# A change to a kernel

A Trainium2 kernel in raw Bass. Each change is traced through the code before it is run; then its result is given, and at the end why.

## The inputs

From the reference program:

~~~python
D_MODEL = 1024
BATCH = 1
SEQ = 1024
DEPTH = 1
CONV_CH = D_MODEL // 2
CONV_WIDTH = 31
DA_HEADS = 4
DA_HEAD_DIM = 64
DA_V_DIM = 2 * DA_HEAD_DIM
ATTN_W = DA_HEADS * DA_V_DIM
N_BRANCH = 2
COL_CONV = 2 * CONV_CH
COL_Q = DA_HEADS * 2 * DA_HEAD_DIM
COL_K = DA_HEADS * 2 * DA_HEAD_DIM
COL_V = ATTN_W
COL_GATE = N_BRANCH * D_MODEL
IN_COLS = COL_CONV + COL_Q + COL_K + COL_V + COL_GATE
N_GROUPS = 4
EXPERTS_PER_GROUP = 8
N_EXPERTS = N_GROUPS * EXPERTS_PER_GROUP
TOP_K_IN_GROUP = 2
D_EXPERT = D_MODEL // 2
Q_BLOCK = 128
ROW_BLOCK = 128
EPS = 1e-6
HEAD_DIM = 64
RWKV_HEADS = 4
RWKV_N = 64
RWKV_W = RWKV_HEADS * RWKV_N
RWKV_DECAY_RANK = 64
RWKV_AAA_RANK = 64
RWKV_GATE_RANK = 128
RWKV_LN_EPS = 64e-5
MLSTM_HEADS = 4
MLSTM_DV = 64
MLSTM_DK = 32
MLSTM_W = MLSTM_HEADS * MLSTM_DV
MLSTM_CONV = 4
MLSTM_CHUNK = 64
GATE_SOFTCAP = 15.0
SWA_Q_HEADS = 4
SWA_KV_HEADS = 2
SWA_WINDOW = 128
SWA_W = SWA_Q_HEADS * HEAD_DIM
SWA_KV_W = SWA_KV_HEADS * HEAD_DIM
FOX_HEADS = 4
def setup_inputs(seed=0):
    out = dict(first_inputs(seed))
    for name, value in second_inputs(seed + 1).items():
        if name != "x":
            out[name + "_2"] = value
    return out
def setup_inputs(seed=0):
    import zlib
    import numpy as np
    out = dict(_drawn_inputs(seed))
    spreads = {}
    factors = {'lambda_q1': 3.038,
     'b_router_group': 3.118,
     'b_router_expert': 3.335,
     'rwkv_w_up_2': 4.029,
     'rwkv_ln_b_2': 6.377,
     'mlstm_conv_b_2': 4.361,
     'mlstm_b_i_2': 8.0,
     'swa_sinks_2': 42.885,
     'ffn_conv_b_2': 5.223}
    for name, (base, spread) in spreads.items():
        noise = np.random.default_rng([zlib.crc32(name.encode()), seed]).standard_normal(out[name].shape)
        drawn = base * np.exp(spread * noise) if base else spread * noise
        out[name] = jnp.asarray(drawn.astype(out[name].dtype))
    for name, factor in factors.items():
        out[name] = (out[name] * factor).astype(out[name].dtype)
    return out
~~~

## The kernel

This version passes the check below. Parts that the changes do not touch are left out, as marked.

~~~python
import math
from contextlib import ExitStack
import numpy as np
import concourse.bass as bass
from concourse import mybir
F32 = mybir.dt.float32
F32R = mybir.dt.float32r
I32 = mybir.dt.int32
U32 = mybir.dt.uint32
ACT = mybir.ActivationFunctionType
ALU = mybir.AluOpType
AX = mybir.AxisListType.X
P = 128
S = 1024
D = 1024
# ... lines 16 to 22 left out
HEADS, HD, VD = 4, 64, 128
# ... lines 24 to 28 left out
ROWS = 2 * S + EXPERTS * P
# ... lines 30 to 109 left out
    def sem(self, name):
        self.sems.append(self.nc.alloc_semaphore(name))
        return self.sems[-1]
# ... lines 113 to 124 left out
        tile, row, _ = self.vplaces[name]
# ... lines 126 to 128 left out
def load_vectors(K, x, x_dram):
# ... lines 130 to 135 left out
    with ExitStack() as scope, nc.Block() as block:
        rows = K.sb(scope, "vector_rows", [P, tiles, P])
# ... lines 138 to 154 left out
        def _(sp):
            sp.dma_start(K.tables["shape_consts"][:], A["shape_consts"]).then_inc(const_landed, 16)
            for j, name in enumerate(("lambda_q1", "lambda_q2", "lambda_k1", "lambda_k2")):
                sp.dma_start(lam4[:, j, :], A[name].to_broadcast([P, HD])).then_inc(lam_landed, 16)
            sp.wait_ge(zeroed, 1)
            for dst, src in sources:
                sp.dma_start(dst, src).then_inc(landed, 16)
        @block.tensor
        def _(pe):
            pe.wait_ge(const_landed, 16)
            pe.wait_ge(landed, 16 * len(sources))
            for t in range(tiles):
                mm = nc.tensor.transpose(K.ps[:, 0, t * P:(t + 1) * P], rows[:, t, :], K.const("ident"))
            mm.then_inc(turned, 1)
        @block.vector
        def _(dve):
            nc.vector.memset(rows[:], 0.0).then_inc(zeroed, 1)
# ... lines 172 to 185 left out
        def _(act):
            for h in range(2):
                half = slice(h * NT // 2, (h + 1) * NT // 2)
                act.dma_start(x[:, half, :], x_dram.rearrange("(t p) d -> p t d", p=P)[:, half, :]).then_inc(x_landed[h], 16)
            act.wait_ge(const_landed, 16)
            for dst, name in ((K.ident_r, "ident"), (K.causal_r, "causal"), (K.causal_t_r, "causal_t")):
                nc.scalar.activation(dst[:], K.const(name), ACT.Copy)
            act.wait_ge(lam_dot, 1)
            nc.scalar.activation(exps[:], dots[:], ACT.Exp).then_inc(lam_exp, 1)
    return x_landed
def norm_and_turn(K, tag, x, gain, hi, lo, room, landed=None, keep=None):
# ... lines 197 to 199 left out
    with ExitStack() as scope, nc.Block() as block:
# ... lines 201 to 208 left out
            def _(sp):
                sp.dma_start(keep.rearrange("(t p) d -> p t d", p=P), x[:]).then_inc(x_kept, 16)
                sp.wait_ge(x_kept, 16)
        @block.scalar
        def _(act):
# ... lines 214 to 223 left out
            def scale(t, b):
                act.wait_ge(turned, t + 1)
                act.sem_inc(begun, 1)
                nc.scalar.activation(xn[:, b, :], x[:, t, :], ACT.Copy, scale=rstd[:, bass.ds(t, 1)]).then_inc(scaled, 1)
            def round_off(t, b):
                act.wait_ge(gained, t + 3)
                act.sem_inc(begun, 1)
                nc.scalar.activation(hi[:, :, bass.ds(t * P, P)], whole[:, b], ACT.Copy).then_inc(rounded, 1)
# ... lines 232 to 264 left out
        def _(pe):
            pe.sem_inc(turned, 2)
            with pe.Fori(0, NT // 2) as i:
                for b in range(2):
                    pe.wait_ge(scaled, i * 2 + (b + 1))
                    pe.wait_ge(gained, i * 2 + (b + 1))
                    for k in range(KT):
                        mm = nc.tensor.transpose(K.ps[:, 2 * b + k // 4, (k % 4) * P:(k % 4 + 1) * P],
                                                 xn[:, b, k * P:(k + 1) * P], K.const("ident"))
                    mm.then_inc(turned, 1)
def project_columns(K, tag, weight, h_hi, h_lo, units, slabs, gates=None, vector=None, stores=None, beside=None):
# ... lines 276 to 283 left out
    SLOTS = 4
    stored = [K.sem(f"{tag}_stored{b}") for b in range(SLOTS)] if stores else []
    with ExitStack() as scope, nc.Block() as block:
# ... lines 287 to 293 left out
        def _(sp):
            for n, pieces in enumerate(pieces_of):
                if n >= 2:
                    sp.wait_ge(split, n - 1)
                for col, m, at in pieces:
                    if n < U:
                        sp.dma_start(w[:, n % 2].rearrange("p (k n) -> p k n", k=KT)[:, :, at:at + m], w_in[:, :, col:col + m],
                                     allow_slow_non_contiguous=True).then_inc(landed[n % 2], 16)
                    else:
                        sp.dma_start(w[:, n % 2, at:at + m], w_in[:, (n - U) % KT, col:col + m]).then_inc(landed[n % 2], 16)
# ... lines 304 to 341 left out
        def _(act):
# ... lines 343 to 345 left out
            def fill(n):
# ... lines 347 to 350 left out
                nc.scalar.activation(w_hi[:, n % 2, 0:sizes[n]], w[:, n % 2, 0:sizes[n]], ACT.Copy).then_inc(rounded, 1)
            def keep(dst, bank, func, scale, targets):
                if targets is None:
# ... lines 354 to 356 left out
                slot = sent[0] % SLOTS
                if in_slot[slot]:
                    act.wait_ge(stored[slot], in_slot[slot])
                staged = stage[:, slot, 0:bank.shape[1]]
# ... lines 361 to 364 left out
                for target, rows in targets:
                    act.dma_start(target, staged[rows]).then_inc(stored[slot], 16)
                    in_slot[slot] += 16
            fill(0)
            fill(1)
            for u, (_, out, scale, func, wait) in enumerate(units):
                if wait is not None:
# ... lines 372 to 379 left out
            for s, (_, out) in enumerate(slabs):
# ... lines 381 to 387 left out
                for t in range(NT):
# ... lines 389 to 392 left out
                    keep(out and out(t), K.ps[:, t, 0:widths[s]], ACT.Copy, 1.0, stores.get((U + s, t)))
                fill(U + s * KT + KT + 1)
            for slot, count in enumerate(in_slot):
                if count:
                    act.wait_ge(stored[slot], count)
        @block.gpsimd
        def _(pool):
            for n, m in enumerate(sizes):
                pool.wait_ge(rounded, n + 1)
                nc.gpsimd.tensor_tensor(w_lo[:, n % 2, 0:m], w[:, n % 2, 0:m], w_hi[:, n % 2, 0:m].bitcast(F32), ALU.subtract) \
                    .then_inc(split, 1)
        @block.vector
        def _(dve):
            if vector is not None:
# ... lines 407 to 417 left out
def project_and_convolve(K, h_hi, h_lo, conv, qkv, room):
# ... lines 419 to 426 left out
    units = []
    for c in range(CT):
        units.append(([(c * P, P, 0)], tokens(y[:, c, :], PAD), 1.0, ACT.Copy, None))
        units.append(([(CONV_CH + c * P, P, 0)], tokens(gate[:, c % 2, :]), 1.0, ACT.Sigmoid,
# ... lines 431 to 444 left out
    project_columns(K, "p", K.A["w_in"], h_hi, h_lo, units, slabs, vector=convolve)
# ... lines 446 to 482 left out
        def _(act):
            for c in range(CT):
                act.wait_ge(centred, c + 1)
                nc.scalar.activation(sq[:, c, :], conv[:, c, :], ACT.Square).then_inc(squared, 1)
            act.wait_ge(ready, 1)
            nc.scalar.activation(rstd[:], rstd[:], ACT.Sqrt).then_inc(rooted, 1)
            for c in range(CT):
                act.wait_ge(whitened, c + 1)
                nc.scalar.activation(conv[:, c, :], conv[:, c, :], ACT.Silu,
                                     scale=K.vec("conv_ln_g", c), bias=K.vec("conv_ln_b", c)).then_inc(opened, 1)
        @block.sync
        def _(sp):
            for c in range(CT):
                sp.wait_ge(opened, c + 1)
                sp.dma_start(kept[c * P:(c + 1) * P], conv[:, c, :]).then_inc(saved, 16)
def group_norm_and_turn(K, tag, src, groups, gain, dst, gate=None, saved=None):
# ... lines 499 to 503 left out
    with ExitStack() as scope, nc.Block() as block:
# ... lines 505 to 508 left out
        if saved is not None:
            @block.sync
            def _(sp):
                sp.wait_ge(*saved)
        @block.scalar
        def _(act):
            with act.Fori(0, NT // 2) as i:
                for b in range(2):
                    act.wait_ge(summed, i * 2 + (b + 1))
                    nc.scalar.activation(sq[:, b, :], src[:, i * 2 + b, :], ACT.Square).then_inc(squared, 1)
            act.wait_ge(meaned, 1)
            nc.scalar.activation(rstd[:], ss[:], ACT.Sqrt).then_inc(rooted, 1)
        @block.vector
        def _(dve):
# ... lines 523 to 555 left out
            if gate is not None:
# ... lines 557 to 569 left out
def part_rows(K, tag, jobs, slots=None):
    nc = K.nc
    rounded, split = K.sem(f"{tag}_rounded"), K.sem(f"{tag}_split")
    with ExitStack() as scope, nc.Block() as block:
# ... lines 574 to 577 left out
        def _(act):
            for n, (src, _, _) in enumerate(jobs):
                if n >= count:
                    act.wait_ge(stored[n % count], 32 * (n // count))
                nc.scalar.activation(hi[0:src.shape[0], n % count, :], src, ACT.Copy).then_inc(rounded, 1)
        @block.vector
        def _(dve):
            for n, (src, _, _) in enumerate(jobs):
                m = src.shape[0]
                dve.wait_ge(rounded, n + 1)
                nc.vector.tensor_tensor(lo[0:m, n % count, :], src, hi[0:m, n % count, :].bitcast(F32), ALU.subtract).then_inc(split, 1)
        @block.sync
        def _(sp):
            for n, (src, to_hi, to_lo) in enumerate(jobs):
                sp.wait_ge(split, n + 1)
                sp.dma_start(to_hi, hi[0:src.shape[0], n % count, :].bitcast(F32)).then_inc(stored[n % count], 16)
                sp.dma_start(to_lo, lo[0:src.shape[0], n % count, :].bitcast(F32)).then_inc(stored[n % count], 16)
            for b in range(count):
                sp.wait_ge(stored[b], 32 * len(range(b, len(jobs), count)))
CHUNKS = [(half, j, max(half * HALF, j * P), (half + 1) * HALF - max(half * HALF, j * P))
          for half in range(2) for j in range(4 * (half + 1))]
def soft_attention(K, tag, q_tiles, k_tiles, values, v_col, dv, o, o_col, paired, exps_room, turned_room, decay=None):
# ... lines 600 to 606 stand in the diff
            for j0 in range(0, t + 1, 4):
                counts[x] += 1
                chunks.append((u, x, j0, min(4, t + 1 - j0), counts[x]))
            last_chunk[u, x] = len(chunks), counts[x]
    kept = [K.sem(f"{tag}_kept{x}") for x in range(outs)]
    k_made, q_made, k_split, q_split, filled, scored, peaked, exped, combined, turned, weighed, finished = (K.sem(f"{tag}_{n}") for n in
        ("k_made", "q_made", "k_split", "q_split", "filled", "scored", "peaked", "exped", "combined", "turned", "weighed", "finished"))
    decay_landed = K.sem(f"{tag}_decay_landed") if decay is not None else None
    with ExitStack() as scope, nc.Block() as block:
        q1 = K.sb(scope, f"{tag}_q1", [P, 4, S], F32R)
        k1 = K.sb(scope, f"{tag}_k1", [P, 4, S], F32R)
        k2 = K.sb(scope, f"{tag}_k2", [P, 4, S], F32R)
        q2 = q1 if decay is None else K.sb(scope, f"{tag}_q2", [P, 4, S], F32R)
        low = K.sb(scope, f"{tag}_low", [P, 2, NT])
        mass = K.sb(scope, f"{tag}_mass", [P, 2, NT])
        share = K.sb(scope, f"{tag}_share", [P, 2, NT])
        factor = K.sb(scope, f"{tag}_factor", [P, NT])
        def own(x):
            return slice(x * HD, (x + 1) * HD)
        def other(x):
            return own(1 - x)
        def score_bank(x, n):
            return K.ps[:, 2 * x:2 * x + 2, :].rearrange("p b n -> p (b n)")[:, 0:n]
        def out_bank(u):
            return K.ps[:, 6 + u % 2, 0:outs * dv]
        def exps_of(u, x):
            return exps_room[u % 2][x][:, 0:units[u][1] + 1, :]
        def slot(i, x):
# ... lines 635 to 652 stand in the diff
            mm = nc.tensor.matmul
            def scores(u, x):
# ... lines 655 to 660 stand in the diff
                        pe.wait_ge(decay_landed, 32 * i + 32)
                if u:
                    pe.wait_ge(exped, 2 * (u - 1) + x + 1)
                n, queries = (t + 1) * P, slice(t * P, (t + 1) * P)
                bank = score_bank(x, n)
                for b in range(0, n, HALF):
                    keys = slice(b, min(b + HALF, n))
                    mm(bank[:, keys], q1[:, slot(i, x), queries], k1[:, slot(i, x), keys], start=True, stop=False)
                    mm(bank[:, keys], q2[:, slot(i, x), queries], k2[:, slot(i, x), keys], start=False, stop=(keys.stop < n))
                mm(bank[:, n - P:n], K.ident_r[:], K.causal_r[:], start=False, stop=True).then_inc(scored, 1)
            def turn_weights(u):
                for c, (of, x, j0, count, _) in enumerate(chunks):
                    if of != u:
                        continue
                    if paired:
# ... lines 676 to 684 left out
            def weigh(u):
                i, t = units[u]
                if u >= 2:
                    pe.wait_ge(finished, u - 1)
                for x in range(outs):
                    pe.wait_ge(kept[x], last_chunk[u, x][1])
                    col = v_col + (i if paired else 2 * i + x) * dv
# ... lines 692 to 697 left out
            for u, (i, t) in enumerate(units):
                if u + 1 < len(units):
                    scores(u + 1, 1)
                if u + 2 < len(units):
                    scores(u + 2, 0)
                turn_weights(u)
                if u:
                    weigh(u - 1)
# ... lines 706 to 718 stand in the diff
                if u >= 2:
                    act.wait_ge(turned, last_chunk[u - 2, 0 if paired else x][0])
                nc.scalar.activation(exps_of(u, x), score_bank(x, (t + 1) * P).rearrange("p (j n) -> p j n", n=P), ACT.Exp, bias=low[:, x, t:t + 1],
                                     accum_out=mass[:, x, t:t + 1]).then_inc(exped, 1)
            def keep_turned(u):
                for c, (of, x, j0, count, _) in enumerate(chunks):
                    if of != u or x:
                        continue
                    act.wait_ge(turned, c + 1)
                    if u >= 2:
                        act.wait_ge(weighed, u - 1)
# ... lines 730 to 736 stand in the diff
                if u + 1 < len(units):
# ... lines 738 to 749 stand in the diff
                for c, (of, x, j0, count, _) in enumerate(chunks):
                    if of != u or not x:
                        continue
                    dve.wait_ge(turned, c + 1)
                    if u >= 2:
# ... lines 755 to 757 left out
            def peaks(u, x):
                i, t = units[u]
                dve.wait_ge(scored, 2 * u + x + 1)
                nc.vector.tensor_reduce(low[:, x, t:t + 1], score_bank(x, (t + 1) * P), AX, ALU.max, negate=True).then_inc(peaked, 1)
            def combine(u):
                i, t = units[u]
# ... lines 764 to 766 left out
                if paired:
# ... lines 768 to 771 left out
            def finish(u):
                i, t = units[u]
                dve.wait_ge(weighed, u + 1)
                place = o[:, t, o_col + i * outs * dv:o_col + (i + 1) * outs * dv]
                nc.vector.tensor_tensor(place.rearrange("p (x n) -> p x n", x=outs), out_bank(u).rearrange("p (x n) -> p x n", x=outs),
                                        share[:, 0:outs, t].unsqueeze(2).to_broadcast([P, outs, dv]), ALU.mult).then_inc(finished, 1)
            def fill(dst, value):
                ones = K.const("ones")[0:HD, 0:1].to_broadcast([HD, S])
                for n in range(4):
                    nc.vector.tensor_scalar(dst[other(n % 2), n, :], ones, value, None, ALU.mult)
            fill(k2, 0.0)
            if decay is not None:
                fill(q2, 1.0)
# ... lines 785 to 804 stand in the diff
def merge_branches(K, h_hi, h_lo, conv, conv_kept, oT, merged):
    nc, A = K.nc, K.A
    w_in = A["w_in"].rearrange("o (k p) n -> p (o k) n", p=P)
    branches = [(A["w_conv_out"].rearrange("o (k p) n -> p (o k) n", p=P), conv, 0, CT),
                (A["w_attn_out"].rearrange("o (k p) n -> p (o k) n", p=P), oT, CT, HEADS)]
    landed = [K.sem(f"m_landed{b}") for b in range(2)]
# ... lines 811 to 814 left out
    with ExitStack() as scope, nc.Block() as block:
# ... lines 816 to 859 left out
        def _(act):
            def fill(c, g):
                act.wait_ge(landed[g], c * 16 + 16)
                nc.scalar.activation(w_hi[:, g], w[:, g], ACT.Copy).then_inc(rounded, 1)
# ... lines 864 to 878 left out
        def _(dve):
            def fill(n, g):
                dve.wait_ge(rounded, n + 1)
                nc.vector.tensor_tensor(w_lo[:, g], w[:, g], w_hi[:, g].bitcast(F32), ALU.subtract).then_inc(split, 1)
# ... lines 883 to 898 left out
def norm_and_route(K, x, rows, logits):
# ... lines 900 to 905 left out
    with ExitStack() as scope, nc.Block() as block:
# ... lines 907 to 913 left out
        def _(sp):
# ... lines 915 to 919 left out
            for t in range(NT):
                sp.wait_ge(scaled, t + 1)
                sp.dma_start(rows[t * P:(t + 1) * P, :], h2[:, t % 2, :]).then_inc(stored[t % 2], 16)
# ... lines 923 to 925 left out
        def _(act):
# ... lines 927 to 929 left out
            with act.Fori(0, NT // 2) as i:
                for b in range(2):
                    act.wait_ge(turned, i * 2 + (b + 3))
                    act.wait_ge(routed, i * 2 + (b + 1))
                    nc.scalar.activation(h2T[:, b], K.ps[:, 2 * b:2 * b + 2, :].rearrange("p c (k n) -> p (c k) n", n=P),
                                         ACT.Copy).then_inc(kept, 1)
# ... lines 936 to 988 left out
class ExpertWeights:
    SLOTS = 12
    def __init__(self, K, scope):
        self.K = K
# ... lines 993 to 996 left out
    def load(self, sp, name, e, slots, free=None, split=None):
        weight = self.K.A[name][0][bass.ds(e, 1)]
        for j, slot in enumerate(slots):
            if split is not None:
                sp.wait_ge(split, free + j)
            if name == "w_down_e":
                dst, src = self.ring[:, slot, :], weight.rearrange("e (p k) n -> p (e k) n", k=FT)[:, j, :]
            else:
                dst = self.ring[:, slot, :].rearrange("p (k n) -> p k n", k=2)
                src = weight.rearrange("e (p k) n -> p (e k) n", k=KT)[:, 2 * j:2 * j + 2, :]
            sp.dma_start(dst, src).then_inc(self.landed[slot], 16)
# ... lines 1008 to 1013 left out
        def _(dve):
            nc.vector.memset(nothing[:], 0.0).then_inc(zeroed, 1)
        @block.sync
        def _(sp):
            sp.wait_ge(zeroed, 1)
            width = nothing.shape[1]
            sp.dma_start(results[sure * P:ROWS].rearrange("(p b) (c d) -> p (b c) d", p=P, d=width),
                         nothing[:].unsqueeze(1).to_broadcast([P, (BLOCKS - sure) * D // width, width])).then_inc(cleared, 16)
def choose_experts(K, logits, weights, dest, expert_of_block, pairs, table, experts):
# ... lines 1023 to 1026 left out
    with ExitStack() as scope, nc.Block() as block:
# ... lines 1028 to 1043 left out
        def rows(ap):
            return ap.unsqueeze(1).to_broadcast([P, NT, ap.shape[1]])
        @block.vector
        def _(dve):
            tt, ts = nc.vector.tensor_tensor, nc.vector.tensor_scalar
            def first_of(equal, rank, pick, out):
                tt(equal, equal, rows(rank), ALU.mult)
# ... lines 1051 to 1053 left out
                tt(out, rows(rank), wide(pick, rank.shape[1]), ALU.is_equal)
# ... lines 1055 to 1061 left out
            tt(gexp[:], g, wide(gpeak[:], GROUPS), ALU.subtract).then_inc(peaked, 1)
# ... lines 1063 to 1086 left out
            tt(gap[:], top[:, 1, :], top[:, 0, :], ALU.subtract).then_inc(peaked, 1)
# ... lines 1088 to 1106 left out
            tt(begins[:], ends[:], padded[:], ALU.subtract)
            dve.drain()
            tt(place[:], K.ps[:, 0, 0:NT * EXPERTS].rearrange("p (t e) -> p t e", e=EXPERTS), rows(begins[:]), ALU.add)
# ... lines 1110 to 1128 left out
        def _(sp):
            sp.wait_ge(owned, 1)
            first, second = (experts.expert(sp, expert_of_block, n) for n in range(2))
            experts.load(sp, "w_gate_e", first, range(4))
            experts.load(sp, "w_up_e", first, range(4, 8))
            experts.load(sp, "w_gate_e", second, range(8, 12))
        @block.scalar
        def _(act):
            act.wait_ge(peaked, 1)
            nc.scalar.activation(gexp[:], gexp[:], ACT.Exp).then_inc(exped, 1)
            act.wait_ge(peaked, 2)
            nc.scalar.activation(gap[:], gap[:], ACT.Exp).then_inc(exped, 1)
        @block.tensor
        def _(pe):
            pe.wait_ge(chosen, 1)
            nc.tensor.matmul(K.ps[:, 0, 0:NT * EXPERTS], K.const("before"), both[:].rearrange("p t e -> p (t e)"),
                             start=True, stop=False, skip_group_check=True)
            for j in range(NT):
                mm = nc.tensor.matmul(K.ps[:, 0, (j + 1) * EXPERTS:(NT + 1) * EXPERTS].rearrange("p (t e) -> p t e", e=EXPERTS),
                                      K.const("ones"), both[:, j, :].unsqueeze(1).to_broadcast([P, NT - j, EXPERTS]),
                                      start=False, stop=(j == NT - 1), skip_group_check=True)
            mm.then_inc(counted, 1)
# ... lines 1151 to 1161 left out
def run_experts(K, rows, table, expert_of_block, pairs, results, experts, cleared):
    nc, A = K.nc, K.A
    SLOTS, PARTS, LEAD = ExpertWeights.SLOTS, 8, 4
# ... lines 1165 to 1171 left out
    with ExitStack() as scope, nc.Block() as block:
# ... lines 1173 to 1211 left out
        def _(sp):
            used = sp.value_load(pairs[0:1, 0:1], min_val=1, max_val=BLOCKS // 2)
            sp.wait_ge(gathered[0], 16)
            def load(name, block, i, b, j):
                n, slot, _ = stream(i, b, j)
# ... lines 1217 to 1300 left out
        def _(act):
# ... lines 1302 to 1304 left out
            def round_w(n, slot, part, landings):
                act.wait_ge(experts.landed[slot], landings)
                act.wait_ge(consumed, n + 1)
                nc.scalar.copy(w_hi[:, part, :], experts.ring[:, slot, :]).then_inc(w_rounded, 1)
            def round_step(i, b, j):
                n, slot, part = stream(i, b, j)
# ... lines 1311 to 1367 left out
        def _(dve):
            tt = nc.vector.tensor_tensor
            def split_w(n, slot, part):
                dve.wait_ge(w_rounded, n + 1)
                tt(w_lo[:, part, :], experts.ring[:, slot, :], w_hi[:, part, :].bitcast(F32), ALU.subtract).then_inc(w_split, 1)
            def split_x(n, b):
                dve.wait_ge(x_rounded, n + 1)
                tt(xT_lo[:, b], x_banks, xT_hi[:, b].bitcast(F32), ALU.subtract).then_inc(x_kept, 1)
# ... lines 1376 to 1380 left out
            def split_mid(blocks):
                dve.wait_ge(mid_rounded, blocks)
                tt(midT_lo[:].rearrange("p k n -> p (k n)"), mid_bank, midT_hi[:].rearrange("p k n -> p (k n)").bitcast(F32),
                   ALU.subtract).then_inc(mid_kept, 1)
# ... lines 1385 to 1422 left out
        def _(act):
            square_rows(K, "a", act, x, junk, added, 0)
        @block.gpsimd
        def _(pool):
            for t in range(NT):
                for c in range(2):
                    pool.indirect_dma_start(y[:, t, c, :], None, results,
                                            bass.IndirectOffsetOnAxis(ap=dest[:, 2 * t + c:2 * t + c + 1], axis=0)) \
                        .then_inc(gathered[t // 2], 16)
        @block.vector
        def _(dve):
            for t in range(NT):
                dve.wait_ge(gathered[t // 2], 64)
                for c in range(2):
                    last = nc.vector.scalar_tensor_tensor(x[:, t, :], y[:, t, c, :], weights[:, t, c:c + 1], x[:, t, :],
                                                          ALU.mult, ALU.add)
                    if c == 0:
                        dve.drain()
                last.then_inc(added, 1)
# ... lines 1442 to 1448 left out
        def _(dve):
            with dve.Fori(0, NT // 2) as i:
                for b in range(2):
                    dve.wait_ge(turned, i * 2 + (b + 1))
                    nc.vector.tensor_copy(stage[:, b, :], src[:, i * 2 + b, :]).then_inc(staged, 1)
# ... lines 1454 to 1465 left out
        def _(act):
            act.sem_inc(kept, 2)
            with act.Fori(0, NT // 2) as i:
                for b in range(2):
                    act.wait_ge(turned, i * 2 + (b + 3))
                    nc.scalar.activation(dst[:, :, bass.ds((i * 2 + b) * P, P)],
                                         K.ps[:, b, 0:tiles * P].rearrange("p (k n) -> p k n", n=P), ACT.Copy) \
                        .then_inc(kept, 1)
# ... lines 1474 to 1480 left out
def project_and_add(K, tag, srcT, depth, weight, gain_row, x, y, src, out, squares=False):
# ... lines 1482 to 1486 left out
    with ExitStack() as scope, nc.Block() as block:
# ... lines 1488 to 1497 left out
        pairs = depth // 2
# ... lines 1499 to 1542 left out
        def _(act):
            def fill(q, b, c):
                act.wait_ge(landed[b], q * 16 + 16)
                act.wait_ge(chunked, q * 2 + (b + 1))
                nc.scalar.activation(w_hi[:, b, :], w[:, b, :], ACT.Copy).then_inc(rounded, 1)
                nc.scalar.activation(s_hi[:, b, :], srcT[:, c, :], ACT.Copy).then_inc(rounded, 1)
# ... lines 1549 to 1574 left out
        def _(dve):
            def fill(q, b, c):
                dve.wait_ge(rounded, q * 4 + (2 * b + 1))
                nc.vector.tensor_tensor(w_lo[:, b, :], w[:, b, :], w_hi[:, b, :].bitcast(F32), ALU.subtract).then_inc(split, 1)
                dve.wait_ge(rounded, q * 4 + (2 * b + 2))
                nc.vector.tensor_tensor(s_lo[:, b, :], srcT[:, c, :], s_hi[:, b, :].bitcast(F32), ALU.subtract).then_inc(split, 1)
# ... lines 1581 to 1619 left out
def ffn_up(K, h_hi, h_lo, room, f):
# ... lines 1621 to 1625 left out
    with ExitStack() as scope, nc.Block() as block:
# ... lines 1627 to 1637 left out
        def _(sp):
            for up in range(2):
                sp.dma_start(w[:, up], w_up[:, :, up * DFF:up * DFF + P]).then_inc(landed[up], 16)
            with sp.Fori(1, FFT) as j:
                for up in range(2):
                    off = sp.snap(j * P + up * DFF)
                    sp.wait_ge(split, j * 2 + (up - 1))
                    sp.dma_start(w[:, up], w_up[:, :, bass.ds(off, P)]).then_inc(landed[up], 16)
# ... lines 1646 to 1660 left out
        def _(act):
            def fill(j, up):
                act.wait_ge(landed[up], j * 16 + 16)
                nc.scalar.activation(w_hi[:, up], w[:, up], ACT.Copy).then_inc(rounded, 1)
            def step(j, b, more):
                act.wait_ge(projected, j * 2 + 1)
                act.wait_ge(done, j + 1)
                nc.scalar.activation(g[:, b, 2:2 + S], banks(b, 0), ACT.Copy).then_inc(kept, 1)
# ... lines 1669 to 1682 left out
        def _(dve):
            def fill(n, up):
                dve.wait_ge(rounded, n + 1)
                nc.vector.tensor_tensor(w_lo[:, up], w[:, up], w_hi[:, up].bitcast(F32), ALU.subtract).then_inc(split, 1)
# ... lines 1687 to 1709 left out
def prepare_mixers(K, Z, R):
    nc, A = K.nc, K.A
    CAP, DK = 15.0, 32
# ... lines 1713 to 1746 left out
        def _(pe):
            pe.wait_ge(landed, 64)
            pe.wait_ge(const_landed, 16)
            nc.tensor.matmul(K.ps[0:4, 0, 0:3 * P], rel[:], K.const("bucket")[0:32, :], start=True, stop=True).then_inc(spread, 1)
            pe.wait_ge(summed, 1)
            for i in range(NT):
                mm = nc.tensor.transpose(K.ps[:, 1, 4 * i:4 * i + 4], keys[:, 0, i * P:(i + 1) * P], K.const("ident")[0:4, 0:4])
            mm.then_inc(turned, 1)
# ... lines 1755 to 1800 left out
def window_attention(K, tag, q_rows, k_rows, v, v_col, o, o_col):
# ... lines 1802 to 1804 left out
    scored, peaked, exped, rated, turned, turned_kept, weighed, stored = (K.sem(f"{tag}_{n}") for n in
        ("scored", "peaked", "exped", "rated", "turned", "turned_kept", "weighed", "stored"))
    begun, rows_filled = K.sem(f"{tag}_begun"), K.sem(f"{tag}_rows_filled")
    with ExitStack() as scope, nc.Block() as block:
# ... lines 1809 to 1826 left out
        def _(sp):
            with sp.Fori(0, 2) as i:
                for x in range(2):
                    row = sp.snap((i * 2 + x) * dk)
                    sp.wait_ge(weighed, i * N + (NT * x + 1))
                    sp.dma_start(qh[0:dk, x, :], q_rows[bass.ds(row, dk), :]).then_inc(loaded[x], 16)
                    sp.dma_start(kh[0:dk, x, :], k_rows[bass.ds(row, dk), :]).then_inc(loaded[x], 16)
        @block.tensor
        def _(pe):
# ... lines 1836 to 1838 left out
            with pe.Fori(0, 2) as i:
                def scores(n):
# ... lines 1841 to 1845 left out
                    nc.tensor.matmul(score_bank(n), K.const("flip"), K.window_bias[:, i * 2 + x, 2 * P - width:2 * P],
                                     start=False, stop=True).then_inc(scored, 1)
# ... lines 1848 to 1873 left out
        def _(dve):
            for rows in (qh, kh):
                nc.vector.memset(rows[dk:P], 0.0).then_inc(rows_filled, 1)
            with dve.Fori(0, 2) as i:
                def peaks(n):
                    x, s = place(n)[0], place(n)[4]
                    dve.wait_ge(scored, i * N + (n + 1))
                    nc.vector.tensor_reduce(low[:, s:s + 1], score_bank(n), AX, ALU.max)
                    dve.drain()
                    nc.vector.tensor_scalar(low[:, s:s + 1], low[:, s:s + 1], K.sinks[:, bass.ds(i * 2 + x, 1)], -1.0,
                                            ALU.max, ALU.mult).then_inc(peaked, 1)
# ... lines 1885 to 1897 left out
        def _(act):
# ... lines 1899 to 1902 left out
            with act.Fori(0, 2) as i:
# ... lines 1904 to 1913 left out
                def keep_turned(n):
                    act.wait_ge(turned, i * N + (n + 3))
                    nc.scalar.activation(pT[:, place(n)[4], 0:place(n)[3]], turn_bank(n), ACT.Copy).then_inc(turned_kept, 1)
# ... lines 1917 to 1931 left out
def mlstm_attention(K, tag, R, values, v_col, o, o_col):
    nc = K.nc
    HM, DK, DV = 4, 32, 64
# ... lines 1935 to 1937 left out
    filled, staged, scored, exped, mixed, weighed, rated, stored, fetching, begun = (K.sem(f"{tag}_{n}") for n in
# ... lines 1939 to 1953 left out
    with ExitStack() as scope, nc.Block() as block:
# ... lines 1955 to 1964 left out
        def _(pool):
            pool.wait_ge(filled, 1)
            with pool.Fori(0, HM // 2) as i:
                for x in range(2):
                    row, line = pool.snap((i * 2 + x) * DK), pool.snap(i * 2 + x)
                    pool.wait_ge(scored, i * (2 * NC) + (NC * x + NC))
                    pool.sem_inc(fetching, 1)
                    for n, (q_part, k_part) in enumerate((("hi", "hi"), ("lo", "hi"), ("hi", "lo"), ("lo", "lo"))):
                        rows = slice(n * DK, (n + 1) * DK)
                        pool.dma_start(q[rows, x, :], R[f"q_{q_part}"][bass.ds(row, DK), :]).then_inc(loaded[x], 16)
                        pool.dma_start(k[rows, x, :], R[f"k_{k_part}"][bass.ds(row, DK), :]).then_inc(loaded[x], 16)
# ... lines 1976 to 1979 left out
        def _(pe):
            mm = nc.tensor.matmul
            pe.sem_inc(weighed, 16)
            pe.sem_inc(scored, 2 * NC)
            pe.wait_ge(filled, 1)
            def scores(i, x, half):
                if half == 0:
                    pe.wait_ge(loaded[x], i * loads + loads)
                for c, j, q0, n in chunks_of(half):
# ... lines 1989 to 1995 left out
                    last.then_inc(scored, 1)
# ... lines 1997 to 2016 left out
        def _(act):
            act.sem_inc(stored, 2)
            def exps(i, x, half):
                for c, j, q0, n in chunks_of(half):
                    act.wait_ge(scored, i * (2 * NC) + (NC * x + c + 2 * NC + 1))
# ... lines 2022 to 2039 left out
        def _(dve):
# ... lines 2041 to 2044 left out
            dve.sem_inc(filled, 1)
# ... lines 2046 to 2069 left out
def mixer_columns(Z, D):
# ... lines 2071 to 2074 left out
    units, stores = [], {}
# ... lines 2076 to 2097 left out
class RwkvGates:
    ORDER = (6, 7, 2, 3, 0, 1, 4, 5)
    def __init__(self, K, scope, z, zm, W, scratch):
        self.K, self.z, self.zm, self.W, self.scratch = K, z, zm, W, scratch
# ... lines 2102 to 2104 left out
        self.scored, self.cut, self.m_saved, self.m_loaded, self.solved, self.t_saved = (K.sem(f"rm_{n}") for n in
            ("scored", "cut", "m_saved", "m_loaded", "solved", "t_saved"))
        self.up, self.g_up = K.sb(scope, "rg_up", [P, RW]), K.sb(scope, "rg_g_up", [P, RW])
        self.rows = K.sb(scope, "rm_rows", [P, CHUNK, CHUNK])
# ... lines 2109 to 2114 left out
    def on_tensor(self, pe, u):
        K, nc, zm = self.K, self.K.nc, self.zm
# ... lines 2117 to 2143 left out
        if u in (17, 18):
            for t in range(4 * (u - 17), 4 * (u - 17) + 4):
# ... lines 2146 to 2149 left out
                for h in range(4):
                    rows = slice(64 * (h % 2), 64 * (h % 2) + 64)
# ... lines 2152 to 2155 left out
                mm.then_inc(self.scored, 1)
    def leave_banks(self, pe):
        pe.wait_ge(self.cut, NT)
    def on_scalar(self, act, n):
        K, nc, zm, A = self.K, self.K.nc, self.zm, self.K.A
# ... lines 2161 to 2189 left out
        if n == 16:
            act.wait_ge(self.projected, 3)
            act.wait_ge(self.spent, 1)
            for j in range(2):
                nc.scalar.activation(self.W["g"][:, j, :], self.banks()[:, j, :], ACT.Copy).then_inc(self.gated, 1)
# ... lines 2195 to 2201 left out
        if n == 22:
            act.wait_ge(self.m_saved, 16 * 8)
            act.dma_start(self.rows[:], self.scratch["minus"]).then_inc(self.m_loaded, 16)
# ... lines 2205 to 2211 left out
    def on_vector(self, dve, kept):
        K, nc, z, zm, W = self.K, self.K.nc, self.z, self.zm, self.W
# ... lines 2214 to 2242 left out
        tt(lw, c, lw, ALU.subtract).then_inc(self.cumulated, 1)
# ... lines 2244 to 2273 left out
        for t in range(NT):
            masked = c[:, t % 2, 0:HALF].rearrange("p (h n) -> p h n", h=4)
            dve.wait_ge(self.scored, t + 1)
# ... lines 2277 to 2281 left out
    def on_vector_last(self, dve):
        nc, rows, inv = self.K.nc, self.rows, self.inverse()
# ... lines 2284 to 2296 left out
def rwkv_chunks(K, zm, W, scratch, y):
    nc = K.nc
    H, N = 4, 64
# ... lines 2300 to 2303 left out
    with ExitStack() as scope, nc.Block() as block:
# ... lines 2305 to 2316 left out
        own = [W["spare"][0:N, x, 0:H * P].rearrange("p (h n) -> p h n", h=H) for x in range(2)]
# ... lines 2318 to 2331 left out
        def _(sp):
            sp.wait_ge(cleared, 1)
            for q in range(4):
                sp.dma_start(solve[q * CHUNK:(q + 1) * CHUNK, :, q * CHUNK:(q + 1) * CHUNK],
                             scratch["inverse"].rearrange("(c u) t s -> c t u s", c=4)[q]).then_inc(solve_loaded, 16)
            sp.wait_ge(solve_loaded, 64)
# ... lines 2338 to 2350 left out
        def _(pe):
            mm = nc.tensor.matmul
            pe.sem_inc(summed, 2)
            def by_token(t, x):
# ... lines 2355 to 2367 left out
                for n, (left, right) in enumerate(((k, kk), (b, r), (k, r))):
                    for h in range(H):
                        last = mm(heads(2 + n, P)[:, h], left[:, h, :], right[:, h, :], start=True, stop=True)
                    last.then_inc(scored, 1)
# ... lines 2372 to 2430 left out
        def _(act):
            act.sem_inc(own_kept, 1)
            def step(t, x, _, __):
                act.wait_ge(turned, t + 1)
                nc.scalar.activation(bk[:], K.ps[:, 0, :].rearrange("p (s h n) -> p s h n", s=2, h=H), ACT.Copy).then_inc(tokens_kept, 1)
                nc.scalar.activation(vt[:], K.ps[:, 1, 0:RW].rearrange("p (h n) -> p h n", h=H), ACT.Copy).then_inc(tokens_kept, 1)
                nc.scalar.activation(xk[:, :, N:2 * N], K.ps[:, 1, RW:2 * RW].rearrange("p (h n) -> p h n", h=H),
                                     ACT.Copy).then_inc(tokens_kept, 1)
                act.wait_ge(crossed, t + 1)
                nc.scalar.activation(xk[:, :, 0:N], heads(5, N), ACT.Copy).then_inc(x_kept, 1)
                act.wait_ge(solved, t + 1)
                nc.scalar.activation(uw[:], heads(1, 2 * N), ACT.Copy, scale=-1.0).then_inc(uw_kept, 1)
# ... lines 2443 to 2506 left out
        def _(pe):
            for n, src in enumerate((y, sq)):
                if n:
                    pe.wait_ge(squared, 1)
                for j in range(2):
                    for h in range(2):
                        mm = nc.tensor.matmul(K.ps[:, 4 * n + 2 * j + h, :], K.const("pair"), src[:, j, h * HALF:(h + 1) * HALF],
                                              start=True, stop=True)
                mm.then_inc(summed, 1)
# ... lines 2516 to 2534 left out
        def _(act):
            act.wait_ge(centred, 1)
            nc.scalar.activation(sq[:], y[:], ACT.Square).then_inc(squared, 1)
            act.wait_ge(meaned, 1)
            nc.scalar.activation(var[:], var[:], ACT.Sqrt).then_inc(rooted, 1)
def first_block(K, x, x_landed):
    x_dram = K.A["x"].rearrange("o s d -> (o s) d")
    rows, results = K.dram("expert_rows", (S, D)), K.dram("expert_results", (ROWS, D))
# ... lines 2543 to 2572 left out
    with ExitStack() as scope:
# ... lines 2574 to 2577 left out
        pairs = K.sb(scope, "pairs", [P, 1], I32)
# ... lines 2579 to 2584 left out
def mixers(K, h_hi, h_lo, h_scope, y_scope):
# ... lines 2586 to 2595 left out
    with ExitStack() as scope:
        sb = lambda name, shape: K.sb(scope, name, shape)
        gates = sb("z_gates", [P, 3, S])
        Z = {"mlstm": sb("z_mlstm", [P, 2, 3 + S]), "gates": gates[0:4]}
        K.tables["rwkv_consts"] = sb("rwkv_table", [P, K.A["rwkv_consts"].shape[1]])
        with ExitStack() as inner:
            z = Z["rwkv"] = K.sb(inner, "z_rwkv", [P, 8, 1 + S])
            zm = K.sb(inner, "rwkv_zm", [P, 8, S])
            W = {"kk": K.sb(inner, "rwkv_kk", [P, 2, S]), "whole": K.sb(inner, "rwkv_whole", [64, 4, S // CHUNK])}
# ... lines 2605 to 2607 left out
                def _(dve):
                    nc.vector.memset(z[:, :, 0:1], 0.0)
                    nc.vector.memset(Z["mlstm"][:, :, 0:3], 0.0)
                @block.sync
                def _(sp):
                    sp.dma_start(K.tables["rwkv_consts"][:], K.A["rwkv_consts"]).then_inc(table_landed, 16)
                    sp.wait_ge(table_landed, 16)
            units, slabs, stores = mixer_columns(Z, targets)
# ... lines 2616 to 2625 left out
        K.window_bias, K.sinks = (K.sb(scope, name, shape, side="right")
                                  for name, shape in (("window_bias", [P, 4, 2 * P]), ("sinks", [P, 4])))
        K.mlstm_keys = K.sb(scope, "mlstm_keys", [P, 4 * NT], side="right")
# ... lines 2629 to 2653 left out
        K = Kernel(nc, A, out, ctx)
# ... lines 2655 to 2698 left out
~~~

## The check

Each version is built for the chip and then run in the instruction-level simulator with its race detector on. The run must end, and the outputs must be finite and agree with the reference within bounds. A version can fail by a data race, a semaphore race, a deadlock, NaN or inf, wrong values, a read of memory that it has not written, or a refusal by the build. The simulator fills memory that was never written with NaN and refuses most reads of bytes that still belong to an earlier tile.

## Change 1, to the kernel above

~~~diff
--- before.py
+++ after.py
@@ -600,7 +600,7 @@
     nc = K.nc
     pairs = q_tiles.shape[1]
     units = [(i, t) for i in range(pairs) for t in range(NT)]
-    outs = 1 if paired else 2
+    outs, q_parts = 1 if paired else 2, 1 if decay is None else 2
     chunks, last_chunk, counts = [], {}, [0, 0]
     for u, (i, t) in enumerate(units):
         for x in range(outs):
@@ -635,18 +635,14 @@
             return 2 * (i % 2) + x
         def last_score(i, x):
             return 2 * (NT * i + NT - 1) + x + 1
-        @block.gpsimd
-        def _(pool):
-            pool.wait_ge(filled, 1)
-            for i in range(pairs):
-                for x in range(2):
-                    if i >= 2:
-                        pool.wait_ge(scored, last_score(i - 2, x))
-                    nc.gpsimd.tensor_copy(q1[own(x), slot(i, x), :], q_tiles[own(x), i, :]).then_inc(q_made, 1)
-                    pool.wait_ge(k_made, 4 * i + 2 * x + 1)
-                    nc.gpsimd.tensor_tensor(k2[own(x), slot(i, x), :], k_tiles[own(x), i, :], k1[own(x), slot(i, x), :].bitcast(F32),
-                                            ALU.subtract).then_inc(k_split, 1)
-                    if decay is not None:
+        if decay is not None:
+            @block.gpsimd
+            def _(pool):
+                pool.wait_ge(filled, 1)
+                for i in range(pairs):
+                    for x in range(2):
+                        if i >= 2:
+                            pool.wait_ge(scored, last_score(i - 2, x))
                         pool.dma_start(k2[(1 - x) * HD:(1 - x) * HD + 2, slot(i, x), :], decay[2 * i + x]).then_inc(decay_landed, 16)
         @block.tensor
         def _(pe):
@@ -655,6 +651,7 @@
                 i, t = units[u]
                 if t == 0:
                     pe.wait_ge(k_made, 4 * i + 2 * x + 2)
+                    pe.wait_ge(q_made, q_parts * (2 * i + x + 1))
                     pe.wait_ge(k_split, 2 * i + x + 1)
                     pe.wait_ge(q_split, 2 * i + x + 1)
                     if decay is not None:
@@ -706,13 +703,15 @@
             weigh(len(units) - 1)
         @block.scalar
         def _(act):
-            def round_off(i, x):
+            def round_keys(i, x):
                 if i >= 2:
                     act.wait_ge(scored, last_score(i - 2, x))
-                nc.scalar.activation(k1[own(x), slot(i, x), :], k_tiles[own(x), i, :], ACT.Copy).then_inc(k_made, 1)
+                for rows in (own(x), other(x)):
+                    nc.scalar.activation(k1[rows, slot(i, x), :], k_tiles[own(x), i, :], ACT.Copy).then_inc(k_made, 1)
+            def round_queries(i, x):
+                nc.scalar.activation(q1[own(x), slot(i, x), :], q_tiles[own(x), i, :], ACT.Copy).then_inc(q_made, 1)
                 if decay is not None:
-                    nc.scalar.activation(q2[own(x), slot(i, x), :], q_tiles[own(x), i, :], ACT.Copy)
-                nc.scalar.activation(k1[other(x), slot(i, x), :], k_tiles[own(x), i, :], ACT.Copy).then_inc(k_made, 1)
+                    nc.scalar.activation(q2[own(x), slot(i, x), :], q_tiles[own(x), i, :], ACT.Copy).then_inc(q_made, 1)
             def exps(u, x):
                 i, t = units[u]
                 act.wait_ge(peaked, 2 * u + x + 1)
@@ -730,7 +729,8 @@
                     nc.scalar.activation(turned_room[u % 2][x][:, j0:j0 + count, :],
                                          K.ps[:, 4 + c % 2, 0:count * P].rearrange("p (j n) -> p j n", n=P), ACT.Copy).then_inc(kept[x], 1)
             for x in range(2):
-                round_off(0, x)
+                round_keys(0, x)
+                round_queries(0, x)
             for x in range(2):
                 exps(0, x)
             for u, (i, t) in enumerate(units):
@@ -738,12 +738,16 @@
                     for x in range(2):
                         exps(u + 1, x)
                 keep_turned(u)
-                if t in (3, 5) and i + 1 < pairs:
-                    round_off(i + 1, t // 2 - 1)
+                if 1 <= t <= 4 and i + 1 < pairs:
+                    (round_keys if t % 2 else round_queries)(i + 1, (t - 1) // 2)
         @block.vector
         def _(dve):
+            def split_keys(i, x):
+                dve.wait_ge(k_made, 4 * i + 2 * x + 1)
+                nc.vector.tensor_tensor(k2[own(x), slot(i, x), :], k_tiles[own(x), i, :], k1[own(x), slot(i, x), :].bitcast(F32),
+                                        ALU.subtract).then_inc(k_split, 1)
             def split_queries(i, x):
-                dve.wait_ge(q_made, 2 * i + x + 1)
+                dve.wait_ge(q_made, q_parts * (2 * i + x) + 1)
                 nc.vector.tensor_tensor(q1[other(x), slot(i, x), :], q_tiles[own(x), i, :], q1[own(x), slot(i, x), :].bitcast(F32),
                                         ALU.subtract).then_inc(q_split, 1)
             def keep_turned(u):
@@ -785,20 +789,21 @@
             dve.drain()
             dve.sem_inc(filled, 1)
             for x in range(2):
+                split_keys(0, x)
                 split_queries(0, x)
             for u, x in ((0, 0), (0, 1), (1, 0)):
                 peaks(u, x)
             for u, (i, t) in enumerate(units):
-                if u + 1 < len(units):
-                    peaks(u + 1, 1)
                 combine(u)
                 if u >= 2:
                     finish(u - 2)
+                if u + 1 < len(units):
+                    peaks(u + 1, 1)
                 if u + 2 < len(units):
                     peaks(u + 2, 0)
                 keep_turned(u)
-                if t in (3, 5) and i + 1 < pairs:
-                    split_queries(i + 1, t // 2 - 1)
+                if 1 <= t <= 4 and i + 1 < pairs:
+                    (split_keys if t % 2 else split_queries)(i + 1, (t - 1) // 2)
             for u in (len(units) - 2, len(units) - 1):
                 finish(u)
             dve.drain()
~~~

### Trace

1. The hunks, in order.
- `q_parts` is 1 without `decay`, else 2.
- The gpsimd block loses its `q1` copy, its `k2` subtraction and its `k_made` wait. Only the `decay` DMAs into two rows of `k2` remain, on `decay_landed`.
- PE `scores` gains a wait on `q_made`.
- ACT: `round_off` becomes `round_keys` (two halves of `k1`, `k_made`) and `round_queries` (`q1`, with decay also `q2`, `q_made`). The start-up calls change.
- ACT loop: the calls run at t = 1..4 instead of 3 and 5.
- DVE: new `split_keys` (`k2`, `k_split`); the `split_queries` count becomes `q_parts * (2 * i + x) + 1`.
- DVE loop: `peaks(u + 1, 1)` moves behind `combine(u)` and `finish(u - 2)`; splits run at t = 1..4.

2. `q_made` counts. ACT calls `round_queries` in the order (0,0), (0,1), (1,0), (1,1), each adding `q_parts`. With decay, (0,0) gives 1, 2; (0,1) gives 3, 4; (1,0) gives 5, 6. DVE waits 2*(2i+x)+1 = 1, 3, 5, which is each `q1` write. PE waits 2*(2i+x+1) = 2, 4, 6, so `q2` is included. Without decay the values are 1, 2, 3 for both. One engine does all the increments, so these counts close.

3. `k_made` counts. `round_keys` writes `own(x)` first and then `other(x)`, one increment each. `split_keys` waits 4i+2x+1: 1, 3, 5, 7, the own half each time. PE waits 4i+2x+2: 2, 4, 6, 8. Both agree.

4. Does `round_queries` overwrite a slot still being read, having no `scored` wait of its own? `slot(i, x)` = 2*(i%2)+x, so pair i+1 reuses the slots of pair i-1. At t=1 ACT runs `round_keys(i+1, 0)`, which waits `last_score(i-1, 0)`; `round_queries(i+1, 0)` follows at t=2 on the same queue. x=1 uses t=3 and t=4. DVE writes `k2[own(x)]` and `q1[other(x)]` only after `k_made` and `q_made`, which come after that wait. No overwrite.

5. Operands of `split_keys`: `k_tiles[own(x)]` and `k1[own(x)]` start on the same partition, 0 or 64, so the Vector engine page's rule about two SBUF inputs in different quadrants is kept. Output `k2[own(x)]` is F32R in SBUF, legal for DVE. `round_queries` reads `q_tiles` in SBUF and writes F32R, as the old `q2` line did on ACT.

6. The fills. `fill(k2, 0.0)` and `fill(q2, 1.0)` write `other(n % 2)` rows of all four slots, then `dve.drain()`, then `filled`. `split_keys(0, 0)` stands after that drain, and PE waits `k_split`, so the zero rows are ordered before the matmuls. ACT's early `q2[own]` writes are on disjoint partitions.

7. Does the moved `peaks(u + 1, 1)` make a cycle? In PE iteration u-1 the order is `scores(u, 1)`, `scores(u+1, 0)`, `turn_weights(u-1)`, `weigh(u-2)`; iteration u opens with `scores(u+1, 1)`. DVE iteration u is now `combine(u)`, `finish(u-2)` (needs `weigh(u-2)`), `peaks(u+1, 1)` (needs `scores(u+1, 1)`), the same order as on PE. For u=0, `combine(0)` needs exps of unit 0, whose peaks (0,0) and (0,1) precede the loop. For u=10, `combine(10)` needs `exps(10, 1)`, whose peak was taken in DVE iteration 9; `finish(8)` needs `weigh(8)` in PE iteration 9, whose kept chunks come from iteration 8. For the last unit the guards skip the peaks. The waits inside `combine` and `turn_weights` are left out; on the printed lines no cycle forms.

8. Late staging. DVE at t=1 of pair i waits for ACT's `round_keys(i+1, 0)` behind `keep_turned(u)`, which needs PE's `turn_weights(u)`; DVE's own `keep_turned(u)` is already issued. First use of pair i+1 is `scores(8(i+1), 0)` in PE iteration 8i+6, after t=4. No deadlock.

9. The removed gpsimd lines took a wait with them: `pool.wait_ge(k_made, 4 * i + 2 * x + 1)`. What did it order besides the subtraction? Before, the DMA for pair 1, x=0 stood behind `k_made` >= 5. That fifth increment came from `round_off(1, 0)` at t=3 of pair 0. ACT reaches it only after exps of unit 0, which need `peaked`, hence `scored`, hence PE past `pe.wait_ge(decay_landed, 32 * i + 32)` with i=0. So pair 1's DMAs were issued only after PE had passed its wait for 32.

10. After the change the pool runs `wait_ge(filled, 1)`, then for i=0 and i=1 no wait at all, since `if i >= 2` is false. With two or more pairs it issues (0,0), (0,1), (1,0), (1,1) back to back, each `.then_inc(decay_landed, 16)` on one semaphore. PE waits for 32 before unit 0, meaning "(0,0) and (0,1) landed". Up to 64 is now in flight, and any 32 of it satisfies the wait.

11. Could the shared queue keep these in order? The Trainium skill's DMA page says a DMA runs on up to 16 engines that finish independently, that two DMAs in flight sharing a semaphore let the later one's early completions fill the count, and that placing both on one queue does not order them. So 32 may hold, for instance, 12 increments of (0,1) and 4 of (1,0). PE could then read the decay rows of slot 1 as the zeros that `fill` left, or half landed. No other printed wait stands between the four DMAs.

12. Is pair 1 reached with `decay` set? The call is left out; `decay[2 * i + x]` takes two entries per pair, and `FOX_HEADS = 4` suggests two pairs. `units` and `2 * i + x` are written for several pairs. For i >= 2 the wait on `last_score(i-2, x)` lets pair 2's DMAs go once pair 0 is scored, possibly before PE waits for pair 1's 64, the same defect.

13. Weighing: counts, slots, operands and the DVE order close on the printed lines. The fault is the unpaced `decay_landed`: the wait for 32 can be met by increments of pair 1's DMAs. Stale decay rows are only possible on some schedules, whereas the ambiguous wait exists on every one, so a detector of semaphore races should meet it first. The remaining doubt is the unseen call with `decay`. The forecast is a semaphore race on `decay_landed`.

Verdict before the run: it fails with a semaphore race (chance of passing: 8 in 100).

### Result

The version failed with a semaphore race.

~~~text
SemaphoreRace: PE (I-11240) waits for semaphore $133 fx_decay_landed >= 32, which can be met by Pool (I-11229) (incremented it to 16), Pool (I-11230) (incremented it to 32) and also by Pool (I-11231) (incremented it to 48), Pool (I-11232) (incremented it to 64): on hardware the wait may pass after either.
~~~

## Trying a fix

Steps 9 to 11 found it. I-11240 is PE's wait for 32; I-11229 and I-11230 are pair 0's DMAs, I-11231 and I-11232 pair 1's. A repair must order pair i's increments behind the first 32 * i, so the pool waits for that count once per pair.

~~~diff
--- before.py
+++ after.py
@@ -641,4 +641,6 @@
                 pool.wait_ge(filled, 1)
                 for i in range(pairs):
+                    if i:
+                        pool.wait_ge(decay_landed, 32 * i)
                     for x in range(2):
                         if i >= 2:
~~~

Pair 1's two DMAs now issue only after `decay_landed` reaches 32, which pair 0's two alone can supply. Their increments are therefore ordered after those that PE's first wait counts, and PE's next wait for 64 counts all four. The new wait stands outside the `x` loop, so nothing of its own pair is in flight. It depends only on DMAs already issued, hence adds no cycle. What remains is a fault that the race hid in left-out waits. Chance of passing: 88 in 100.

The patched version passed the check.

The patch cures the fault: `pool.wait_ge(decay_landed, 32 * i)` puts a later pair's increments behind the 32 that PE's first wait counts. The "must" in the try is too strict: ordering pair i's increments after PE's earlier wait, as before the change, would also do, and so would a semaphore for each pair. The rest of the change stays. The patch gives up the overlap of one pair's decay DMAs with the next pair's. The run confirms the patched version in the simulator; it was not run on a chip. No second fault showed, though the run tested no hunk alone, nor necessarily more than two pairs.

## Why change 1 failed

The DMA page gives the rule: one DMA's 16 increments come from engines that finish independently, so a count that a later DMA on the same semaphore can also feed does not show which DMAs have landed. An increment that a wait does not count is safe when ordered after that wait, or after the increments that it counted. Before the change the `k_made` wait gave the first kind of order; the patch gives the second.

A chip could be harmed: the page reports stale data seen on trn2 from such sharing, and PE could read decay rows still zero from `fill(k2, 0.0)`. Harm to this kernel was not run.

The trace in hindsight. The forecast of a semaphore race on `decay_landed` was right, and steps 9 to 11 decided it. Recounted, 16 of (0,0), 12 of (0,1) and 4 of (1,0) do make 32. The result settles step 12's doubt about the left-out call: increments up to 64 show that the DMAs of at least two pairs were issued. Step 12's case of i >= 2 did not arise in the message; the patch covers it too, since its wait stands before each later pair. Step 7 rested partly on waits left out inside `combine` and `turn_weights`; the patched version keeps the moved `peaks` and ran to its end.

To carry over. When compute work is taken off a queue that also issues DMAs, check whether a wait removed with it was what ordered later DMAs' increments of a shared semaphore after an earlier wait, or after the increments that this wait counts.
